# Hybrid SSD and attention layer followed by a routed mixture of experts

A Trainium2 kernel in Tile, and a series of changes to it. Each change is traced through the code, then its result is given.

The kernel projects 512 tokens through SSD and forget-gated attention branches, using float32r high and low parts in three matmuls, and then runs the output projection, norms and router logits in four 128-row blocks. `Mem` hands out 512-column units of large SBUF tiles, and each `Banks` rotates some of the eight PSUM banks. For each of 16 experts, `body` handles tiles of 64 token slots: an indirect DMA gathers half rows from `h2d`, PE computes the up and down products with weights streamed by `Experts`, and an indirect DMA adds the results into `moed`. Tiles beyond the third of an expert go through `over`, and a last layer norm produces `out`. Tile orders engines and DMAs by the tiles they access, while `in_order` pins the program order of PE, VectorE and ScalarE instructions.

## The inputs

The reference program's inputs, by name, type and shape:

~~~text
x: float32 [1, 512, 1024]
c: float32 [1, 1024]
w_mod: float32 [1, 1024, 6144]
b_mod: float32 [1, 6144]
w_in: float32 [1, 1024, 6680]
conv_w: float32 [1, 4, 2048]
conv_b: float32 [1, 2048]
dt_bias: float32 [1, 16]
a_log: float32 [1, 16]
d_skip: float32 [1, 16]
ssd_norm_w: float32 [1, 1024]
forget_b: float32 [1, 8]
w_ssd_o: float32 [1, 1024, 1024]
w_att_o: float32 [1, 512, 1024]
w_o: float32 [1, 1024, 1024]
ln1_g: float32 [1, 1024]
ln1_b: float32 [1, 1024]
w_router_group: float32 [1, 1024, 4]
b_router_group: float32 [1, 4]
w_router_expert: float32 [1, 1024, 16]
b_router_expert: float32 [1, 16]
w_gate: float32 [1, 16, 1024, 512]
w_up: float32 [1, 16, 1024, 512]
w_down: float32 [1, 16, 512, 1024]
ln2_g: float32 [1, 1024]
ln2_b: float32 [1, 1024]
~~~

## The kernel

This version passes the check below. Parts that the changes do not touch are left out, as marked.

~~~python
from contextlib import ExitStack, contextmanager
import concourse.bass as bass
import concourse.tile as tile
from concourse import mybir
from concourse.bass import ds
from concourse.masks import make_identity
from concourse._compat import with_exitstack
F32 = mybir.dt.float32
F32R = mybir.dt.float32r
BF16 = mybir.dt.bfloat16
I32 = mybir.dt.int32
AF = mybir.ActivationFunctionType
ALU = mybir.AluOpType
AX = mybir.AxisListType
P = 128
S = 512
D = 1024
NT = S // P
KT = D // P
FF = 512
NE = 16
ALPHA = 2.0 ** 0.25
EPS = 1e-5
NEG = -1.0e30
BIG = 32768.0
UNIT = 512
EVAC = 400
DUE = 8, 4, 4
H = P // 2
INL = 3
MAXO = 10
class Chunk:
    def __init__(self, mem, tl, u0, n):
        self.mem, self.tl, self.u0, self.n = mem, tl, u0, n
        self.ap = mem.tiles[tl][:, u0 * UNIT:(u0 + n) * UNIT]
    def v(self, *dims):
        n = 1
        for d in dims:
            n *= d
        a = self.ap[:, :n]
        if len(dims) == 1:
            return a
        if len(dims) == 2:
            return a.rearrange("p (a b) -> p a b", b=dims[1])
        return a.rearrange("p (a b c) -> p a b c", b=dims[1], c=dims[2])
    def free(self):
        self.mem.free(self)
class Mem:
    def __init__(self, pool, name, n_units, dtype, per_tile=4, tags=()):
        self.tiles, self.state, self.clock, self.name, self.kept, self.packed = [], [], 0, name, 0, False
        while n_units > 0:
            n = min(per_tile, n_units)
            kw = dict(tag=tags[len(self.tiles)], bufs=1) if len(self.tiles) < len(tags) else {}
            self.tiles.append(pool.tile([P, n * UNIT], dtype, name=f"{name}{len(self.tiles)}", **kw))
            self.state.append([0] * n)
            n_units -= n
    def room(self, n, reserve=0):
        if sum(x is not None for st in self.state for x in st) < n + reserve:
            return False
        return any(None not in st[u:u + n] for st in self.state for u in range(0, len(st) - n + 1, n))
    def alloc(self, n):
        best = None
        for t, st in enumerate(self.state):
            for u in range(0, len(st) - n + 1, n):
                run = st[u:u + n]
                if None in run:
                    continue
                key = (n < 4 and t < self.kept, self.packed and None not in st, max(run), t, u)
                if best is None or key < best:
                    best = key
        if best is None:
            raise RuntimeError(f"{self.name}: no room for {n} units: {self.state}")
        t, u = best[-2:]
        for i in range(u, u + n):
            self.state[t][i] = None
        return Chunk(self, t, u, n)
    def free(self, ch):
        self.clock += 1
        for i in range(ch.u0, ch.u0 + ch.n):
            assert self.state[ch.tl][i] is None
            self.state[ch.tl][i] = self.clock
class Banks:
    def __init__(self, tiles):
        self.tiles, self.i = tiles, 0
    def get(self):
        self.i += 1
        return self.tiles[(self.i - 1) % len(self.tiles)]
@with_exitstack
def hybrid_layer(ctx: ExitStack, tc: tile.TileContext, A, out):
    nc = tc.nc
    cp = ctx.enter_context(tc.tile_pool(name="cp", bufs=1))
    psp = ctx.enter_context(tc.tile_pool(name="psp", bufs=1, space=bass.MemoryType.PSUM))
    banks = [psp.tile([P, 512], F32, name=f"bank{i}") for i in range(8)]
# ... lines 94 to 96 left out
    FM = Mem(cp, "fm", 52, F32)
    RM = Mem(cp, "rm", 48, F32R, tags=[f"both{n}" for n in range(12)])
# ... lines 99 to 103 left out
    rowd = tc.dram_tile([24, S], F32, name="rowd")
    def row_bcast(src, n, off=0):
        return bass.AP(tensor=src.tensor, offset=src.offset + off, ap=[[0, P], [1, n]])
    xts = []
# ... lines 108 to 121 left out
    def load_wdf():
        nc.sync.dma_start(wdf[:, :, 0:16], w_in_k[:, :, 3072:3088])
        nc.sync.dma_start(wdf[:, :, 16:24], w_in_k[:, :, 4624:4632])
    w_mod_k = w_mod.rearrange("(k p) n -> p k n", p=P)
    def mod_load(c0):
        raw = FM.alloc(4)
        nc.sync.dma_start(raw.v(KT, 256), w_mod_k[:, :, c0:c0 + 256])
        return raw
    def mod_pair(j, kh):
        raw = FM.alloc(4)
        for t, c0 in enumerate((D, 0)):
            nc.sync.dma_start(raw.v(4, 512)[:, :, t * 256:(t + 1) * 256],
                              w_mod_k[:, 4 * kh:4 * kh + 4, c0 + j * 256:c0 + (j + 1) * 256])
        return raw
    mod0 = [mod_pair(0, kh) for kh in range(2)]
    ident = cp.tile([P, P], F32, name="ident")
    make_identity(nc, ident)
    itf = cp.tile([P, P], F32, name="itf")
    nc.gpsimd.iota(itf, pattern=[[1, P]], base=0, channel_multiplier=0, allow_small_or_imprecise_dtypes=True)
    pcol = cp.tile([P, 1], F32, name="pcol")
    nc.gpsimd.iota(pcol, pattern=[[1, 1]], base=0, channel_multiplier=1, allow_small_or_imprecise_dtypes=True)
    tri = cp.tile([P, P], F32, name="tri")
    nc.vector.tensor_scalar(tri, itf, pcol, None, op0=ALU.is_ge)
    negm = cp.tile([P, P], F32, name="negm")
    nc.vector.tensor_scalar(negm, itf, pcol, NEG, op0=ALU.is_gt, op1=ALU.mult)
    ones = cp.tile([P, P], F32, name="ones")
    nc.vector.memset(ones, 1.0)
    epsc = cp.tile([P, 1], F32, name="epsc")
    nc.vector.memset(epsc, EPS)
    bias24 = cp.tile([P, 24], F32, name="bias24")
    nc.gpsimd.dma_start(bias24[:, 0:16], row_bcast(A["dt_bias"], 16))
    nc.gpsimd.dma_start(bias24[:, 16:24], row_bcast(A["forget_b"], 8))
    nega = cp.tile([P, 16], F32, name="nega")
    nc.gpsimd.dma_start(nega, row_bcast(A["a_log"], 16))
    dsr = cp.tile([P, 16], F32, name="dsr")
    nc.gpsimd.dma_start(dsr, row_bcast(A["d_skip"], 16))
    dsk = cp.tile([P, 8], F32, name="dsk")
# ... lines 159 to 161 left out
    cols = cp.tile([P, 112], F32, name="cols")
# ... lines 163 to 165 left out
    ctan = cp.tile([P, KT], F32, name="ctan")
    nc.scalar.activation(ctan, cols[:, 0:8], AF.Tanh, scale=0.5)
    cact = cp.tile([P, KT], F32, name="cact")
# ... lines 169 to 175 left out
    def ln_stats(src, name):
        st = cp.tile([P, 2, 6], F32, name=f"st_{name}")
        mv = cp.tile([P, 4], F32, name=f"mv_{name}")
        for hf in range(2):
            nc.vector.bn_stats(st[:, hf, :], src[:, hf * 512:(hf + 1) * 512])
        nc.vector.bn_aggr(mv[:, 0:2], st)
        nc.scalar.activation(mv[:, 2:3], mv[:, 1:2], AF.Sqrt, bias=epsc)
        nc.vector.reciprocal(mv[:, 2:3], mv[:, 2:3])
        return mv
# ... lines 185 to 189 left out
    def split(hi, lo, src):
        ins = nc.scalar.copy(hi, src)
        nc.vector.tensor_tensor(lo, src, hi.bitcast(F32), op=ALU.subtract)
        return ins
    class Stream:
        def __init__(self):
            self.raws, self.parts, self.raw_of = [], [], {}
            self.nload = self.nsplit = self.ntake = 0
            self.load_ahead, self.split_ahead = 3, 2
        def add(self, units, loads, parts):
            for n, part in enumerate(parts):
                self.parts.append((len(self.raws), n == len(parts) - 1) + part)
            self.raws.append((units, loads))
        def load(self, upto, must):
            while self.nload < len(self.raws) and self.nload <= upto:
                units, loads = self.raws[self.nload]
                if self.nload > must and not FM.room(units):
                    return
                raw = FM.alloc(units)
                loads(raw)
                self.raw_of[self.nload] = raw
                self.nload += 1
# ... lines 212 to 234 left out
        def take(self):
            self.pump()
            self.ntake += 1
            r = self.parts[self.ntake - 1][1:]
            self.parts[self.ntake - 1] = (self.parts[self.ntake - 1][0],)
            return r
# ... lines 241 to 244 left out
        def loads(raw):
            r = raw.v(k_tiles, n * P)
            j = 0
            while j < n:
                m = 1
                while j + m < n and offs[j + m] == offs[j] + m * P:
                    m += 1
                ws.issued = nc.sync.dma_start(r[:, :, j * P:(j + m) * P], wk[:, :, offs[j]:offs[j] + m * P])
                j += m
        def view(j):
            return lambda raw: raw.v(k_tiles, n * P)[:, :, j * P:(j + 1) * P]
        u = k_tiles * P // UNIT
        ws.add(u * n, loads, [(u, view(j), (k_tiles, P)) for j in range(n)])
    def rows_of(w, k0, nk):
        return w.rearrange("(k p) n -> p k n", p=P)[:, k0:k0 + nk, :]
    def add_rows(w, k0, nk, n):
        def loads(raw):
            nc.sync.dma_start(raw.v(nk, n), rows_of(w, k0, nk))
        def view(t):
            return lambda raw: raw.v(2, D)[:, t, :]
        ws.add(4, loads, [(2, view(t), (D,)) for t in range(2)])
# ... lines 266 to 282 left out
    class Experts:
        def __init__(self, experts, raws):
            self.src = []
            for wg_, wu_, wd_ in experts:
                self.src += [(rows_of(w, k0, 4), 4, FF) for k0 in (0, 4) for w in (wg_, wu_)]
                self.src += [(rows_of(wd_, k0, 2), 2, D) for k0 in (0, 2)]
            self.raws, self.nload, self.ndrop = raws, 0, 0
        def load(self):
            while self.nload < len(self.src) and self.nload < self.ndrop + len(self.raws):
                src, nk, n = self.src[self.nload]
                nc.sync.dma_start(self.piece(self.nload).rearrange("p (a b) -> p a b", b=n), src)
                self.nload += 1
        def piece(self, n):
            return self.raws[n % len(self.raws)]
        def up(self, e, k):
            assert self.nload >= 6 * e + 4
            return [self.piece(6 * e + 2 * (k // 4) + n)[:, k % 4 * FF:(k % 4 + 1) * FF] for n in range(2)]
        def down(self, e, k):
            assert self.nload >= 6 * e + 6
            return [self.piece(6 * e + 4 + k // 2)[:, k % 2 * D + n * 512:k % 2 * D + (n + 1) * 512]
                    for n in range(2)]
        def drop(self, n):
            self.ndrop += n
            self.load()
    ew = Experts([(wg_all[e], wu_all[e], wd_all[e]) for e in range(NE)], [])
    modc = cp.tile([P, 16], F32, name="modc")
    def mod_sum(raws, accs):
        for k in range(KT):
            for raw, acc in zip(raws, accs):
                r = raw.v(KT, 256)[:, k, :]
                if k == 0:
                    nc.vector.tensor_scalar(acc, r, cact[:, 0:1], None, op0=ALU.mult)
                else:
                    nc.vector.scalar_tensor_tensor(acc, r, cact[:, k:k + 1], acc, op0=ALU.mult, op1=ALU.add)
        for raw in raws:
            raw.free()
    def mm3(pt, whi, wlo, act, nk, ks=None):
        for k in ks if ks is not None else range(nk):
            ah, al = act[k]
            nc.tensor.matmul(pt, whi[:, k, :], ah.ap, start=(k == 0), stop=False)
            nc.tensor.matmul(pt, whi[:, k, :], al.ap, start=False, stop=False)
            nc.tensor.matmul(pt, wlo[:, k, :], ah.ap, start=False, stop=(k == nk - 1))
# ... lines 325 to 368 left out
    def proj(act, nk):
        hi, lo, hv, lv = ws.take()
        pt = mm.get()
        mm3(pt, hv, lv, act, nk)
        hi.free()
        lo.free()
        return pt
# ... lines 376 to 382 left out
    i2 = cp.tile([48, 24], F32, name="i2")
# ... lines 384 to 426 left out
    fo = cp.tile([P, 8], F32, name="fo")
# ... lines 428 to 446 left out
    def row_of(h):
        r = FM.alloc(1)
        nc.gpsimd.dma_start(r.ap, bass.AP(tensor=rowd.tensor, offset=rowd.offset + h * S, ap=[[0, P], [1, S]]))
        return r
# ... lines 451 to 472 left out
    def proj_in():
        return ready.pop(0) if ready else proj(hT, KT)
    for g in range(4):
# ... lines 476 to 536 left out
        for t in range(2):
            j = 2 * g + t
            Ms = []
            E = FM.alloc(1)
            for h in range(2 * j + 2, 2 * j + 4):
                sums_of[h] = row_of(h)
            for hh in range(2):
                h = 2 * j + hh
                M = sums_of.pop(h)
# ... lines 546 to 602 left out
    for j in range(4):
# ... lines 604 to 614 left out
        mxs = cp.tile([P, 2, NT, 2], F32, name=f"mxs{j}")
        fr = [sums_of.pop(16 + 2 * j + hh) for hh in range(2)]
        fm_ = []
        for hh in range(2):
            m = FM.alloc(1)
            nc.vector.tensor_tensor(m.v(NT, P), fr[hh].v(NT, P), negm[:, None, :].to_broadcast([P, NT, P]),
                                    op=ALU.subtract)
            fm_.append(m)
        if j < 3:
            for h in range(18 + 2 * j, 20 + 2 * j):
                sums_of[h] = row_of(h)
        for i in range(NT):
            w = (i + 1) * P
            pss = [sc.get(), sc.get()]
            for (hh, hs), ps in zip(heads, pss):
                nc.tensor.matmul(ps[:, 0:w], q.ap[hs, i * P:(i + 1) * P], kk.ap[hs, 0:w], start=True, stop=True)
            PTs = []
            for (hh, hs), ps in zip(heads, pss):
                L = FM.alloc(1)
                fq = fcs[:, i, 2 * j + hh:2 * j + hh + 1]
                if i:
                    nc.vector.scalar_tensor_tensor(L.ap[:, 0:i * P], ps[:, 0:i * P], fq, fr[hh].ap[:, 0:i * P],
                                                   op0=ALU.add, op1=ALU.subtract)
                nc.vector.scalar_tensor_tensor(L.ap[:, i * P:w], ps[:, i * P:w], fq, fm_[hh].ap[:, i * P:w],
                                               op0=ALU.add, op1=ALU.subtract)
                mx = mxs[:, hh, i, 0:1]
                sm_ = mxs[:, hh, i, 1:2]
                nc.vector.tensor_reduce(mx, L.ap[:, 0:w], axis=AX.X, op=ALU.max, negate=True)
                nc.scalar.activation(L.ap[:, 0:w], L.ap[:, 0:w], AF.Exp, bias=mx, accum_out=sm_)
                nc.vector.reciprocal(sm_, sm_)
                nc.vector.tensor_scalar(L.ap[:, 0:w], L.ap[:, 0:w], sm_, None, op0=ALU.mult)
                pp = tr.get()
                for c in range(i + 1):
                    nc.tensor.transpose(pp[:, c * P:(c + 1) * P], L.ap[:, c * P:(c + 1) * P], ident)
                L.free()
                PT = FM.alloc(1)
                if i % 2:
                    nc.vector.tensor_copy(PT.ap[:, 0:w], pp[:, 0:w])
                else:
                    nc.scalar.copy(PT.ap[:, 0:w], pp[:, 0:w])
                PTs.append(PT)
            for c in range(i + 1):
                for (hh, hs), PT in zip(heads, PTs):
                    nc.tensor.matmul(po[hs, i * P:(i + 1) * P], vt.ap[:, c * P + hh * 64:c * P + hh * 64 + 64],
                                     PT.ap[:, c * P:(c + 1) * P], start=(c == 0), stop=(c == i))
            for PT in PTs:
# ... lines 661 to 667 left out
            t.free()
    mm.tiles = banks[0:3]
    r64c.free()
    br = cp.tile([P, 20], F32, name="br")
    wr = cp.tile([P, KT, 20], F32, name="wr")
    with tc.issue_after(ws.issued.ins):
        nc.sync.dma_start(wr[:, :, 0:4], A["w_router_group"][0].rearrange("(k p) n -> p k n", p=P))
        nc.sync.dma_start(wr[:, :, 4:20], A["w_router_expert"][0].rearrange("(k p) n -> p k n", p=P))
        nc.sync.dma_start(moed[S:S + P, :], x2[0:P, :])
        nc.sync.dma_start(out[0], bass.AP(tensor=A["ln2_b"].tensor, offset=A["ln2_b"].offset, ap=[[0, S], [1, D]]))
        nc.sync.dma_start(br[:, 0:4], row_bcast(A["b_router_group"], 4))
        nc.sync.dma_start(br[:, 4:20], row_bcast(A["b_router_expert"], 16))
    todo = []
    def mod_row(idx, plus, row, col=None):
        def piece(j):
            acc = FM.alloc(1)
            a = acc.v(256)
            mod_sum([mod_load(idx * D + j * 256)], [a])
            bt = acc.ap[0:1, 256:512]
            nc.sync.dma_start(bt, b_mod[0:1, idx * D + j * 256:idx * D + (j + 1) * 256])
            nc.vector.tensor_tensor(a[0:1], a[0:1], bt, op=ALU.add)
            pt = tr.get()
            nc.tensor.matmul(pt[:, 0:256], ones, a, start=True, stop=True)
            if col is not None:
                for t in range(2):
                    nc.tensor.matmul(pt[:, 256 + t:257 + t], a[:, t * P:(t + 1) * P], ones[:, 0:1],
                                     start=True, stop=True)
                nc.vector.tensor_scalar(col[:, 2 * j:2 * j + 2], pt[:, 256:258], plus, None, op0=ALU.add)
            nc.vector.tensor_scalar(row[:, j * 256:(j + 1) * 256], pt[:, 0:256], plus, None, op0=ALU.add)
            acc.free()
        todo.extend((lambda j=j: piece(j)) for j in range(4))
    gt1c, gt2c, sc2c, sh2c = (FM.alloc(2) for _ in range(4))
    gt1, gt2, sc2, sh2 = (c_.v(D) for c_ in (gt1c, gt2c, sc2c, sh2c))
    col2 = cp.tile([P, 2, KT], F32, name="col2")
# ... lines 702 to 705 left out
    def some(due):
        while todo and len(todo) > 16 - due:
            todo.pop(0)()
    ys = []
    for j in range(8):
        pt = proj(gT, KT)
        y = FM.alloc(1)
        nc.scalar.mul(y.ap, pt, 0.5)
        ys.append(y)
        some(DUE[0] * (j + 1) // 8)
# ... lines 716 to 719 left out
    for j in range(4):
        hi, lo = RM.alloc(1), RM.alloc(1)
        nc.scalar.copy(hi.ap, oF[j].ap)
        nc.vector.tensor_tensor(lo.ap, oF[j].ap, hi.ap.bitcast(F32), op=ALU.subtract)
        oF[j].free()
        oT.append((hi, lo))
    ya = []
    for j in range(8):
        pt = proj(oT, 4)
        y = FM.alloc(1)
        nc.scalar.mul(y.ap, pt, 0.5)
        ya.append(y)
        some(DUE[0] + DUE[1] * (j + 1) // 8)
# ... lines 733 to 755 left out
    def rtile(nm, shape, dt=F32):
        if dt is I32:
            return cp.tile(shape, dt, name=f"rt_{nm}")
        n = 1
        for d in shape[1:]:
            n *= d
        w = n if dt is F32 else -(-n // 2)
        a = rtc[0][:, rtc[1]:rtc[1] + w]
        if dt is not F32:
            a = a.bitcast(dt)[:, 0:n]
        rtc[1] += -(-w // 2) * 2
        for ax_ in range(len(shape) - 1, 1, -1):
            a = a.rearrange("p (a b) -> p a b", b=shape[ax_]) if ax_ == len(shape) - 1 else \
                a.rearrange("p (a b) c -> p a b c", b=shape[ax_])
        return a
# ... lines 771 to 816 left out
        def over(a, m):
            return a[:, sl].unsqueeze(2).to_broadcast([P, n, m])
        def first_max(mx, src, t, m):
            nc.vector.tensor_reduce(mx[:, sl], src, axis=AX.X, op=ALU.max)
            if n == 1:
                nc.vector.scalar_tensor_tensor(t[:, sl], src, mx[:, sl], rev[:, None, 0:m], op0=ALU.is_equal,
                                               op1=ALU.mult)
            else:
                nc.vector.tensor_tensor(t[:, sl], src, over(mx, m), op=ALU.is_equal)
                nc.vector.tensor_tensor(t[:, sl], t[:, sl], rev[:, None, 0:m].to_broadcast([P, n, m]), op=ALU.mult)
            nc.vector.tensor_reduce(tmx[:, sl], t[:, sl], axis=AX.X, op=ALU.max)
# ... lines 828 to 847 left out
    def ranks(sl):
        for i in range(sl.start, sl.stop):
            pr = brk[:, i * 20:(i + 1) * 20]
            for c in range(i):
                nc.tensor.matmul(pr, onesb, selb[:, c, :], start=(c == 0), stop=False)
            nc.tensor.matmul(pr, trisb, selb[:, i, :], start=(i == 0), stop=True)
        pr = brk[:, 20 * sl.start:20 * sl.stop].rearrange("p (c n) -> p c n", n=20)
        nc.vector.scalar_tensor_tensor(rk[:, sl], pr,
                                       1.0, selb[:, sl], op0=ALU.add, op1=ALU.mult)
    @contextmanager
    def in_order(engines):
        traced = nc.cur_bb.bb.instructions
        n, prev = len(traced), {}
        yield
        for ins in traced[n:]:
            if ins.engine in engines:
                if ins.engine in prev:
                    tc.add_manual_dep(ins, prev[ins.engine], mybir.DependencyInfo(
                        mybir.DependencyClass.NoSync, mybir.DependencyReason.DATA), reason="in_order")
                prev[ins.engine] = ins.name
    h2s, h2Ts, wps = [None] * NT, [None] * NT, [None] * NT
    def w_o(i):
        wps[i] = [mm2.get(), mm2.get()]
        tsl = slice(i * P, (i + 1) * P)
        for halves in ((0,), (1,)) if i == NT - 1 else ((0, 1),):
            for k in range(KT):
                mh, ml = mg[k]
                wh, wl = wo[k][0:2]
                for sta, mov in ((mh, wh), (mh, wl), (ml, wh)):
                    for hf in halves:
                        nc.tensor.matmul(wps[i][hf], sta.ap[:, tsl], mov.ap[:, hf * 512:(hf + 1) * 512],
                                         start=(k == 0 and sta is mh and mov is wh),
                                         stop=(k == KT - 1 and sta is ml))
    def norms(i):
        r, mv = xrs[i], cp.tile([P, 8], F32, name=f"mv_{i}")
# ... lines 883 to 888 left out
        for n, (dst, gain, bias, acc) in enumerate(((r, ln1g, ln1b, mv[:, 4:5]), (h2, sc2, sh2, None))):
# ... lines 890 to 897 left out
            else:
                nc.vector.scalar_tensor_tensor(dst, h2, v_, bias, op0=ALU.mult, op1=ALU.add)
        nc.gpsimd.dma_start(h2d[i * P:(i + 1) * P, :], h2)
    def transposed(i):
        h2Ts[i] = FM.alloc(2)
        h2T, h2 = h2Ts[i].v(D), h2s[i].v(D)
        for hf in range(2):
            pt = tr.get()
            for k in range(4):
                nc.tensor.transpose(pt[:, k * P:(k + 1) * P], h2[:, (4 * hf + k) * P:(4 * hf + k + 1) * P], ident)
            nc.scalar.copy(h2T[:, hf * 512:(hf + 1) * 512], pt)
        h2s[i].free()
    def logits(i):
        h2T = h2Ts[i].v(D)
        for k in range(KT):
            nc.tensor.matmul(blg[:, i * 20:(i + 1) * 20], h2T[:, k * P:(k + 1) * P], wr[:, k, :],
                             start=(k == 0), stop=(k == KT - 1))
        h2Ts[i].free()
    def keep_x1(i):
        r = xrs[i]
        nc.scalar.mul(r, r, ALPHA)
        nc.gpsimd.dma_start(moed[i * P:(i + 1) * P, :], r)
    ET = mybir.EngineType
    i3, h3 = NT - 1, [slice(hf * 512, (hf + 1) * 512) for hf in range(2)]
    st3 = cp.tile([P, 2, 6], F32, name="st3")
    mv3 = cp.tile([P, 4], F32, name="mv3")
    t3, h23 = [], []
    def stat3():
        nc.vector.bn_aggr(mv3[:, 0:2], st3)
        nc.scalar.activation(mv3[:, 2:3], mv3[:, 1:2], AF.Sqrt, bias=epsc)
        nc.vector.reciprocal(mv3[:, 2:3], mv3[:, 2:3])
    def last_sum():
        t, r = t3[0].v(D), xrs[i3]
        for hf, hs in enumerate(h3):
            nc.vector.tensor_tensor(t[:, hs], wps[i3][hf], gt1[:, hs], op=ALU.mult)
            nc.vector.scalar_tensor_tensor(r[:, hs], r[:, hs], ALPHA, t[:, hs], op0=ALU.mult, op1=ALU.add)
            nc.vector.bn_stats(st3[:, hf, :], r[:, hs])
        stat3()
    def last_norms():
        t, r = t3[0].v(D), xrs[i3]
        for hf, hs in enumerate(h3):
            nc.vector.scalar_tensor_tensor(r[:, hs], r[:, hs], mv3[:, 0:1], ln1g[:, hs], op0=ALU.subtract, op1=ALU.mult)
            nc.vector.scalar_tensor_tensor(r[:, hs], r[:, hs], mv3[:, 2:3], ln1b[:, hs], op0=ALU.mult, op1=ALU.add)
            nc.vector.bn_stats(st3[:, hf, :], r[:, hs])
        stat3()
        nc.vector.scalar_tensor_tensor(mv3[:, 3:4], mv3[:, 0:1], -1.0, mv3[:, 2:3], op0=ALU.mult, op1=ALU.mult)
        for hf, hs in enumerate(h3):
            nc.scalar.activation(t[:, hs], r[:, hs], AF.Identity, bias=mv3[:, 3:4], scale=mv3[:, 2:3])
    def last_h2():
        h23.append(FM.alloc(2))
        h2, h2T = h23[0].v(D), h2Ts[i3].v(D)
        for hf, hs in enumerate(h3):
            pt = tr.get()
            for k in range(4 * hf, 4 * hf + 4):
                nc.tensor.transpose(pt[:, k % 4 * P:(k % 4 + 1) * P], h2T[:, k * P:(k + 1) * P], ident)
            nc.scalar.copy(h2[:, hs], pt)
        nc.gpsimd.dma_start(h2d[i3 * P:(i3 + 1) * P, :], h2)
    def last_logits():
        t = t3[0].v(D)
        h2Ts[i3] = FM.alloc(2)
        h2T = h2Ts[i3].v(D)
        for hf in range(2):
            pt = tr.get()
            for k in range(4 * hf, 4 * hf + 4):
                nc.tensor.transpose(pt[:, k % 4 * P:(k % 4 + 1) * P], t[:, k * P:(k + 1) * P], ident)
            for k in range(4 * hf, 4 * hf + 4):
                nc.scalar.activation(h2T[:, k * P:(k + 1) * P], pt[:, k % 4 * P:(k % 4 + 1) * P], AF.Identity,
                                     bias=col2[:, 1, k:k + 1], scale=col2[:, 0, k:k + 1])
        for k in range(KT):
            nc.tensor.matmul(blg3[:, 0:20], h2T[:, k * P:(k + 1) * P], wr[:, k, :], start=(k == 0), stop=(k == KT - 1))
    bgu, bys, bhid, bix = (banks[0], banks[1], banks[1]), [banks[2], banks[6]], banks[5], banks[7]
    h2d2 = h2d.rearrange("s (h d) -> (s h) d", h=2)
    moed2 = moed.rearrange("s (h d) -> (s h) d", h=2)
    xgs, xTs, sgs, yos, ohs = {}, {}, [], [], []
    hidT = []
    def setup_experts():
        for c_ in (gt1c, sc2c, sh2c):
            c_.free()
        FM.packed = True
        for e, t in ((0, 0), (0, 1), (1, 0), (1, 1), (0, 2)):
            xgs[e, t] = FM.alloc(1).ap
            xTs[e, t] = FM.alloc(1).ap
        xgs[1, 2], xTs[1, 2] = xgs[0, 2], xTs[0, 2]
        sgs.extend(FM.alloc(1).ap for _ in range(2))
        yos.extend(FM.alloc(1).ap for _ in range(2))
        hidT.append(FM.alloc(1).v(4, H))
        for _ in range(3):
            a = FM.alloc(1).ap.bitcast(BF16)
            ohs.extend(a[:, n * 512:(n + 1) * 512].rearrange("p (c s) -> p c s", s=P) for n in range(2))
        for a in (*(xgs[e, t] for e, t in ((0, 0), (0, 1), (1, 0), (1, 1), (0, 2))), *sgs):
            nc.gpsimd.memset(a, 0.0)
        while FM.room(4):
            ew.raws.append(FM.alloc(4).ap)
        ew.raws.append(xrc[1].ap)
        ew.load()
    ixs = [[rtile(f"ix{e}{t}", [P, 1], I32) for t in range(INL)] for e in range(3)]
    gws = [[rtile(f"gw{e}{t}", [P, 1]) for t in range(INL)] for e in range(3)]
    ixl = [rtile(f"ixl{e}", [P, 1], I32) for e in range(2)]
    gwl = [rtile(f"gwl{e}", [P, 1]) for e in range(2)]
    rkx = rtile("rkx", [P, NT])
    def onehots(oh, ranks, slots):
        for c in range(NT):
            nc.vector.tensor_scalar(oh[:, c, :], slots, ranks[:, c:c + 1], None, op0=ALU.is_equal)
    def tokens(oh, au, ix, gw, xg, n0=0, n1=5, at=128):
        pi = bix[:, at + n0:at + n1]
        nc.tensor.matmul(pi, onesb, bigb[:, n0:n1], start=True, stop=False)
        for c in range(NT):
            nc.tensor.matmul(pi, oh[:, c, :], au(c)[:, n0:n1], start=False, stop=(c == NT - 1))
        if n0 == 0:
            nc.vector.tensor_scalar(ix, bix[:, at:at + 1], bix[:, at + 1:at + 2], half, op0=ALU.add, op1=ALU.add)
            nc.gpsimd.indirect_dma_start(out=xg, out_offset=None, in_=h2d2,
                                         in_offset=bass.IndirectOffsetOnAxis(ap=ix[:, 0:1], axis=0),
                                         bounds_check=2 * S - 1, oob_is_err=False)
        if n1 == 5:
            nc.vector.tensor_reduce(gw, bix[:, at + 2:at + 5], axis=AX.X, op=ALU.add)
    def oh_of(e, t):
        return ohs[t if e or t == 2 else 3 + t]
    def tile_ranks(e, t):
        onehots(oh_of(e, t), rk[:, :, e], itbs[t])
    def tile_tokens(e, t, n0=0, n1=5):
        tokens(oh_of(e, t), lambda c: aux[:, c, e, :], ixs[e % 3][t], gws[e % 3][t], xgs[e % 2, t], n0, n1,
               128 + 8 * (e % 2 * 3 + t))
    def x_columns(xg, xT):
        pt = tr.get()
        for b in range(4):
            nc.tensor.transpose(pt[:, b * P:(b + 1) * P], xg[:, b * P:(b + 1) * P], ident)
        nc.scalar.copy(xT, pt)
    def gates_of_all():
        ge = rtile("ge", [P, NT, 4])
        nc.vector.tensor_tensor(ge, lgg, gm.unsqueeze(2).to_broadcast([P, NT, 4]), op=ALU.subtract)
        nc.scalar.activation(ge, ge, AF.Exp)
        gp, ew, p1, p2 = (rtile(n, [P, NT]) for n in ("gp", "ew", "p1", "p2"))
        nc.vector.tensor_tensor(ew, m2c, m1c, op=ALU.subtract)
        nc.scalar.activation(ew, ew, AF.Exp)
        nc.vector.tensor_tensor(oh2, selb[:, :, 0:16], oh1, op=ALU.subtract)
        nc.vector.tensor_reduce(gp, ge, axis=AX.X, op=ALU.add)
        nc.vector.scalar_tensor_tensor(p1, ew, 1.0, gp, op0=ALU.add, op1=ALU.mult)
        nc.vector.reciprocal(p1, p1)
        nc.vector.tensor_tensor(p2, p1, ew, op=ALU.mult)
        nc.vector.tensor_tensor(oh1, oh1, p1.unsqueeze(2).to_broadcast([P, NT, 16]), op=ALU.mult)
        nc.vector.tensor_tensor(oh2, oh2, p2.unsqueeze(2).to_broadcast([P, NT, 16]), op=ALU.mult)
        gates = rtile("gates", [P, NT, 16])
        nc.vector.tensor_tensor(gates, oh1, oh2, op=ALU.add)
        for t in range(3):
            nc.vector.tensor_copy(aux[:, :, :, 2 + t], gates)
            if t < 2:
                nc.vector.tensor_tensor(gates, gates, aux[:, :, :, 2 + t], op=ALU.subtract)
    NB = S // H - INL
    cnt = rtile("cnt", [P, 16])
    cnti = rtile("cnti", [P, 17], I32)
    ext = rtile("ext", [P, NB, 16])
    nov = rtile("nov", [P, 1])
    pc = banks[1][:, 0:20]
    def counts(c0, c1):
        for c in range(c0, c1):
            nc.tensor.matmul(pc, onesb, selb[:, c, :], start=(c == 0), stop=(c == NT - 1))
    def over_counts():
        nc.vector.tensor_copy(cnt, pc[:, 0:16])
        nc.vector.tensor_copy(cnti[:, 0:16], cnt)
        for b in range(NB):
            nc.vector.tensor_scalar(ext[:, b, :], cnt, float((b + INL) * H) + 0.5, None, op0=ALU.is_gt)
        nc.vector.tensor_reduce(nov, ext, axis=AX.XY, op=ALU.add)
        nc.vector.tensor_copy(cnti[:, 16:17], nov)
    jk = FM.alloc(2)
    t3.append(FM.alloc(2))
    first3, last1 = slice(0, NT - 1), slice(NT - 1, NT)
    with in_order((ET.PE, ET.DVE, ET.Activation)):
        for i in range(NT):
            w_o(i)
            if i in (1, 2):
                norms(i - 1)
                keep_x1(i - 1)
        norms(2)
        keep_x1(2)
        for hi, lo in mg:
            hi.free()
            lo.free()
        for t in wo:
            t[0].free()
            t[1].free()
        for st_ in RM.state:
            st_[:] = [None] * 4
        BM = Mem(cp, "bm", 48, F32, tags=[f"both{n}" for n in range(12)])
        while BM.room(4):
            ew.raws.append(BM.alloc(4).ap)
        ew.raws.append(xrc[0].ap)
        ew.load()
        jk.free()
        transposed(0)
        transposed(1)
        last_sum()
        logits(0)
        transposed(2)
        logits(1)
        logits(2)
        last_norms()
        ew.raws.append(ln1c.ap)
        ew.load()
        route(first3)
        last_logits()
        keep_x1(i3)
        ranks(first3)
        counts(0, NT - 1)
        last_h2()
        for c_ in (t3[0], h23[0], h2Ts[i3]):
            c_.free()
        setup_experts()
# ... lines 1105 to 1108 left out
        for e, t in early:
            tile_ranks(e, t)
            tile_tokens(e, t, 0, 2)
        over_counts()
        for t in range(2):
            x_columns(xgs[0, t], xTs[0, t])
        gates_of_all()
        nc.vector.tensor_copy(gt2[H:P, 0:512], gt2[H:P, 512:1024])
    gt2h = gt2[:, 0:512]
    def up(strm, e, xT, bank):
        for k in range(KT):
            for n, w in enumerate(strm.up(e, k)):
                nc.tensor.matmul(bank[n * H:(n + 1) * H], xT[:, (2 * (k % 4) + k // 4) * H:(2 * (k % 4) + k // 4 + 1) * H],
                                 w, start=(k == 0), stop=(k == KT - 1))
    def hidden(bank, sg):
        nc.scalar.activation(sg[H:P], bank[0:H], AF.Silu)
        nc.vector.tensor_tensor(sg[H:P], sg[H:P], bank[H:P], op=ALU.mult)
    def hidden_columns(sg):
        for t in range(4):
            nc.tensor.transpose(bhid[:, t * P:(t + 1) * P], sg[:, t * P:(t + 1) * P], ident)
        nc.vector.tensor_copy(hidT[0], bhid.rearrange("p (k s) -> p k s", s=P)[:, :, H:P])
    def down(strm, e, bank):
        for k in range(4):
            for n, w in enumerate(strm.down(e, k)):
                nc.tensor.matmul(bank[n * H:(n + 1) * H], hidT[0][:, k, :], w, start=(k == 0), stop=(k == 3))
    def add(bank, yo, ix, gw):
        nc.vector.scalar_tensor_tensor(yo, bank, gw, gt2h, op0=ALU.mult, op1=ALU.mult)
        nc.gpsimd.indirect_dma_start(out=moed2, in_=yo, in_offset=None, compute_op=ALU.add,
                                     out_offset=bass.IndirectOffsetOnAxis(ap=ix[:, 0:1], axis=0),
                                     bounds_check=2 * S - 1, oob_is_err=False)
    def body(e, t):
        bank, by, yo, sg = bgu[t], bys[t % 2], yos[t % 2], sgs[t % 2]
        with in_order((ET.PE, ET.DVE, ET.Activation)):
            if t == 0:
                if e + 2 < NE:
                    for u in range(2):
                        tile_ranks(e + 2, u)
                tile_ranks(e, 2)
            if t == 1:
                tile_tokens(e, 2)
            up(ew, e, xTs[e % 2, t], bank)
            if e == 0 and t == 0:
                for e_, t_ in early:
                    tile_tokens(e_, t_, 2, 5)
            hidden(bank, sg)
            nc.vector.tensor_copy(ixl[e % 2], ixs[e % 3][t])
            nc.vector.tensor_copy(gwl[e % 2], gws[e % 3][t])
            if t:
                down(ew, e, by)
                add(by, yo, ixs[e % 3][t - 1], gws[e % 3][t - 1])
            elif e:
                down(ew, e - 1, by)
                add(by, yo, ixl[1 - e % 2], gwl[1 - e % 2])
                ew.drop(2)
            if t == 0 and e + 1 < NE:
                for u in range(2):
                    x_columns(xgs[1 - e % 2, u], xTs[1 - e % 2, u])
            if t == 1:
                x_columns(xgs[e % 2, 2], xTs[e % 2, 2])
            hidden_columns(sg)
            if t == 0 and e + 2 < NE:
                for u in range(2):
                    tile_tokens(e + 2, u)
    n_toks = [nc.values_load(cnti[0:1, e:e + 1], min_val=0, max_val=S) for e in range(NE)]
    n_over = nc.values_load(cnti[0:1, 16:17], min_val=0, max_val=MAXO)
    n_raw = len(ew.raws)
    assert n_raw >= 18
    for e in range(NE):
        body(e, 0)
        with tc.If(n_toks[e] > H):
            body(e, 1)
            with tc.If(n_toks[e] > 2 * H):
                body(e, 2)
        if e + 1 < NE:
            ew.drop(4)
    down(ew, NE - 1, bys[0])
    add(bys[0], yos[0], ixl[(NE - 1) % 2], gwl[(NE - 1) % 2])
    spare = [ew.piece(6 * (NE - 3) + n) for n in range(18)]
    ms, gs = ([spare[6 + 2 * a + i // 2][:, i % 2 * D:(i % 2 + 1) * D] for i in range(NT)] for a in range(2))
    ln2g = spare[10][:, 0:D]
    nc.sync.dma_start(ln2g, row_bcast(A["ln2_g"], D))
    rtc[:] = spare[10][:, D:2 * D], 0
    cum, own, start_ = (rtile(n, [P, 16]) for n in ("cum", "own", "start"))
    done, ohe = (rtile(n, [P, MAXO, 16]) for n in ("done", "ohe"))
    oe, ob = (rtile(n, [P, MAXO]) for n in ("oe", "ob"))
    oei = rtile("oei", [P, MAXO], I32)
    rkt = rtile("rkt", [P, NT, 16])
    auxt = rtile("auxt", [P, NT, 5, 16])
    auxf = rtile("auxf", [P, NT, 5])
    auxc = rtile("auxc", [P, NT, 5], BF16)
    def over_tables():
        nc.vector.tensor_reduce(own, ext.rearrange("p b e -> p e b"), axis=AX.X, op=ALU.add)
        nc.vector.tensor_copy(cum, own)
        for e in range(1, 16):
            nc.vector.tensor_tensor(cum[:, e:e + 1], cum[:, e:e + 1], cum[:, e - 1:e], op=ALU.add)
        nc.vector.tensor_tensor(start_, cum, own, op=ALU.subtract)
        nc.vector.tensor_tensor(done, cum[:, None, :].to_broadcast([P, MAXO, 16]),
                                itf[:, 0:MAXO].unsqueeze(2).to_broadcast([P, MAXO, 16]), op=ALU.is_le)
# ... lines 1207 to 1210 left out
        nc.vector.tensor_reduce(ob, done, axis=AX.X, op=ALU.add)
        nc.vector.tensor_tensor(ob, itf[:, 0:MAXO], ob, op=ALU.subtract)
        nc.vector.tensor_scalar(ob, ob, float(H), float(INL * H), op0=ALU.mult, op1=ALU.add)
        nc.vector.tensor_scalar(oe, oe, 15.0, None, op0=ALU.min)
        nc.vector.tensor_copy(oei, oe)
    def over(t):
        if t == 0:
            over_tables()
        e_reg = nc.sync.value_load(oei[0:1, t:t + 1], min_val=0, max_val=NE - 1)
        strm = Experts([[w[ds(e_reg, 1)].rearrange("e k n -> (e k) n") for w in (wg_all, wu_all, wd_all)]], spare[0:6])
        strm.load()
        nc.vector.tensor_tensor(rkt, rk[:, :, 0:16], ohe[:, t:t + 1, :].to_broadcast([P, NT, 16]), op=ALU.mult)
        nc.vector.tensor_reduce(rkx, rkt, axis=AX.X, op=ALU.add)
        nc.vector.tensor_scalar(rkx, rkx, ob[:, t:t + 1], None, op0=ALU.subtract)
        for c in range(NT):
            nc.vector.tensor_tensor(auxt[:, c], aux[:, c].rearrange("p e s -> p s e"),
                                    ohe[:, t:t + 1, :].to_broadcast([P, 5, 16]), op=ALU.mult)
        nc.vector.tensor_reduce(auxf, auxt, axis=AX.X, op=ALU.add)
        nc.vector.tensor_copy(auxc, auxf)
        onehots(ohs[0], rkx, itb)
        tokens(ohs[0], lambda c: auxc[:, c, :], ixs[0][0], gws[0][0], xgs[0, 0])
        x_columns(xgs[0, 0], xTs[0, 0])
        up(strm, 0, xTs[0, 0], bgu[0])
        hidden(bgu[0], sgs[0])
        hidden_columns(sgs[0])
        down(strm, 0, bys[1])
        add(bys[1], yos[1], ixs[0][0], gws[0][0])
    with ExitStack() as nest:
        for t in range(MAXO):
            nest.enter_context(tc.If(n_over > t))
            over(t)
    for i in range(NT):
        nc.sync.dma_start(ms[i], moed[i * P:(i + 1) * P, :])
    for i in range(NT):
        mv = ln_stats(ms[i], f"y{i}")
        nc.vector.tensor_scalar(mv[:, 3:4], mv[:, 0:1], -1.0, None, op0=ALU.mult)
        nc.vector.scalar_tensor_tensor(gs[i], ms[i], mv[:, 3:4], ln2g, op0=ALU.add, op1=ALU.mult)
        nc.scalar.mul(gs[i], gs[i], mv[:, 2:3])
        nc.gpsimd.dma_start(out[0, i * P:(i + 1) * P, :], gs[i], accum_op=ALU.add)
_INS = ['x', 'c', 'w_mod', 'b_mod', 'w_in', 'conv_w', 'conv_b', 'dt_bias', 'a_log', 'd_skip', 'ssd_norm_w',
        'forget_b', 'w_ssd_o', 'w_att_o', 'w_o', 'ln1_g', 'ln1_b', 'w_router_group', 'b_router_group',
        'w_router_expert', 'b_router_expert', 'w_gate', 'w_up', 'w_down', 'ln2_g', 'ln2_b']
def kernel(**inputs):
    import numpy as _np
    import concourse.bacc as _bacc
    import concourse.tile as _tile
    from concourse import mybir as _mybir
    from concourse.bass_utils import run_bass_kernel_spmd as _run
    nc = _bacc.Bacc("TRN2", target_bir_lowering=False, num_devices=1)
    arrays, args = {}, {}
    for name in _INS:
        a = _np.ascontiguousarray(inputs[name])
        arrays[f"in_{name}"] = a
        args[name] = nc.dram_tensor(f"in_{name}", a.shape, _mybir.dt.from_np(a.dtype), kind="ExternalInput").ap()
    out = nc.dram_tensor("out_0", (1, S, D), F32, kind="ExternalOutput").ap()
    with _tile.TileContext(nc) as tc:
        hybrid_layer(tc, args, out)
    r = _run(nc, [arrays], core_ids=[0])
    return r.results[0]["out_0"]
~~~

## The check

Each version is built for the chip and then run in the instruction-level simulator with its race detector on. The run must end, and the outputs must be finite and agree with the reference within bounds. A version can fail by a data race (a PSUM bank conflict among them), a semaphore race, a deadlock, NaN or inf, wrong values, a read of memory that it has not written, or a refusal by the build. The simulator fills memory that was never written with NaN and refuses most reads of bytes that still belong to an earlier tile. Tile gives a tile its slot at its first write; tiles of one tag take their slots in the order in which the code first writes them, while other ready work may be reordered; a deadlock over slots is found when the kernel is built.

## Change 1, to the kernel above

~~~diff
--- before.py
+++ after.py
@@ -674,7 +674,6 @@
         nc.sync.dma_start(wr[:, :, 0:4], A["w_router_group"][0].rearrange("(k p) n -> p k n", p=P))
         nc.sync.dma_start(wr[:, :, 4:20], A["w_router_expert"][0].rearrange("(k p) n -> p k n", p=P))
         nc.sync.dma_start(moed[S:S + P, :], x2[0:P, :])
-        nc.sync.dma_start(out[0], bass.AP(tensor=A["ln2_b"].tensor, offset=A["ln2_b"].offset, ap=[[0, S], [1, D]]))
         nc.sync.dma_start(br[:, 0:4], row_bcast(A["b_router_group"], 4))
         nc.sync.dma_start(br[:, 4:20], row_bcast(A["b_router_expert"], 16))
     todo = []
@@ -951,7 +950,7 @@
             for k in range(4 * hf, 4 * hf + 4):
                 nc.tensor.transpose(pt[:, k % 4 * P:(k % 4 + 1) * P], h2T[:, k * P:(k + 1) * P], ident)
             nc.scalar.copy(h2[:, hs], pt)
-        nc.gpsimd.dma_start(h2d[i3 * P:(i3 + 1) * P, :], h2)
+            nc.scalar.dma_start(h2d[i3 * P:(i3 + 1) * P, hs], h2[:, hs])
     def last_logits():
         t = t3[0].v(D)
         h2Ts[i3] = FM.alloc(2)
@@ -970,22 +969,25 @@
     moed2 = moed.rearrange("s (h d) -> (s h) d", h=2)
     xgs, xTs, sgs, yos, ohs = {}, {}, [], [], []
     hidT = []
+    kinds = (0, 0), (0, 1), (1, 0), (1, 1), (0, 2)
+    def clear_early(BM):
+        for et in kinds:
+            xgs[et] = BM.alloc(1).ap
+        sgs.extend(BM.alloc(1).ap for _ in range(2))
+        for a in (*xgs.values(), *sgs):
+            nc.gpsimd.memset(a, 0.0)
     def setup_experts():
         for c_ in (gt1c, sc2c, sh2c):
             c_.free()
         FM.packed = True
-        for e, t in ((0, 0), (0, 1), (1, 0), (1, 1), (0, 2)):
-            xgs[e, t] = FM.alloc(1).ap
-            xTs[e, t] = FM.alloc(1).ap
+        for et in kinds:
+            xTs[et] = FM.alloc(1).ap
         xgs[1, 2], xTs[1, 2] = xgs[0, 2], xTs[0, 2]
-        sgs.extend(FM.alloc(1).ap for _ in range(2))
         yos.extend(FM.alloc(1).ap for _ in range(2))
         hidT.append(FM.alloc(1).v(4, H))
         for _ in range(3):
             a = FM.alloc(1).ap.bitcast(BF16)
             ohs.extend(a[:, n * 512:(n + 1) * 512].rearrange("p (c s) -> p c s", s=P) for n in range(2))
-        for a in (*(xgs[e, t] for e, t in ((0, 0), (0, 1), (1, 0), (1, 1), (0, 2))), *sgs):
-            nc.gpsimd.memset(a, 0.0)
         while FM.room(4):
             ew.raws.append(FM.alloc(4).ap)
         ew.raws.append(xrc[1].ap)
@@ -1078,6 +1080,8 @@
         for st_ in RM.state:
             st_[:] = [None] * 4
         BM = Mem(cp, "bm", 48, F32, tags=[f"both{n}" for n in range(12)])
+        BM.packed = True
+        clear_early(BM)
         while BM.room(4):
             ew.raws.append(BM.alloc(4).ap)
         ew.raws.append(xrc[0].ap)
@@ -1185,8 +1189,9 @@
     add(bys[0], yos[0], ixl[(NE - 1) % 2], gwl[(NE - 1) % 2])
     spare = [ew.piece(6 * (NE - 3) + n) for n in range(18)]
     ms, gs = ([spare[6 + 2 * a + i // 2][:, i % 2 * D:(i % 2 + 1) * D] for i in range(NT)] for a in range(2))
-    ln2g = spare[10][:, 0:D]
+    ln2g, ln2b = spare[10][:, 0:D], spare[11][:, 0:D]
     nc.sync.dma_start(ln2g, row_bcast(A["ln2_g"], D))
+    nc.sync.dma_start(ln2b, row_bcast(A["ln2_b"], D))
     rtc[:] = spare[10][:, D:2 * D], 0
     cum, own, start_ = (rtile(n, [P, 16]) for n in ("cum", "own", "start"))
     done, ohe = (rtile(n, [P, MAXO, 16]) for n in ("done", "ohe"))
@@ -1241,12 +1246,20 @@
             over(t)
     for i in range(NT):
         nc.sync.dma_start(ms[i], moed[i * P:(i + 1) * P, :])
-    for i in range(NT):
-        mv = ln_stats(ms[i], f"y{i}")
-        nc.vector.tensor_scalar(mv[:, 3:4], mv[:, 0:1], -1.0, None, op0=ALU.mult)
-        nc.vector.scalar_tensor_tensor(gs[i], ms[i], mv[:, 3:4], ln2g, op0=ALU.add, op1=ALU.mult)
-        nc.scalar.mul(gs[i], gs[i], mv[:, 2:3])
-        nc.gpsimd.dma_start(out[0, i * P:(i + 1) * P, :], gs[i], accum_op=ALU.add)
+    mvs = [cp.tile([P, 4], F32, name=f"mv_y{i}") for i in range(NT)]
+    with in_order((ET.DVE, ET.Activation)):
+        nc.scalar.activation(mvs[0][:, 3:4], epsc, AF.Sqrt)
+        for i in range(NT):
+            st = cp.tile([P, 2, 6], F32, name=f"st_y{i}")
+            mv = mvs[i]
+            for hf in range(2):
+                nc.vector.bn_stats(st[:, hf, :], ms[i][:, hf * 512:(hf + 1) * 512])
+            nc.vector.bn_aggr(mv[:, 0:2], st)
+            nc.scalar.activation(mv[:, 2:3], mv[:, 1:2], AF.Sqrt, bias=epsc)
+            nc.vector.scalar_tensor_tensor(gs[i], ms[i], mv[:, 0:1], ln2g, op0=ALU.subtract, op1=ALU.mult)
+            nc.vector.reciprocal(mv[:, 2:3], mv[:, 2:3])
+            nc.vector.scalar_tensor_tensor(gs[i], gs[i], mv[:, 2:3], ln2b, op0=ALU.mult, op1=ALU.add)
+            nc.sync.dma_start(out[0, i * P:(i + 1) * P, :], gs[i])
 _INS = ['x', 'c', 'w_mod', 'b_mod', 'w_in', 'conv_w', 'conv_b', 'dt_bias', 'a_log', 'd_skip', 'ssd_norm_w',
         'forget_b', 'w_ssd_o', 'w_att_o', 'w_o', 'ln1_g', 'ln1_b', 'w_router_group', 'b_router_group',
         'w_router_expert', 'b_router_expert', 'w_gate', 'w_up', 'w_down', 'ln2_g', 'ln2_b']
~~~

The change drops the `ln2_b` prefill of `out` and the accumulating store, adds `ln2b` from `spare[11]` before a plain store, splits the `h2d` store in `last_h2`, and moves `xgs` and `sgs` into `BM`. Two things are to be checked: whether `xgs` and `sgs` are zeroed before use and share no bytes with `ew.raws`, and whether `spare[11]` has no other use while it holds `ln2b`.

`clear_early(BM)` takes seven single units with `BM.packed = True`. The key in `alloc` prefers a tile that already holds a `None`, so they fill four units of tile 0 and three of tile 1. `nc.gpsimd.memset` writes all seven, ahead of `tile_tokens` and `hidden`, and Tile orders these accesses of one tile. The tags `both0` and `both1` make the memsets wait until the `RM` tiles in those slots are released, and the last printed readers of `RM`, in `w_o`, are traced before. `while BM.room(4)` then finds only tiles 2 to 11 whole, so the ten entries it gives `ew.raws` share no bytes with `xgs` or `sgs`.

`spare[11]` is piece 78 + 11 = 89, the last `down` piece of expert 14. Its last reader is `down(ew, e - 1, by)` in `body(15, 0)`, traced before the `ln2b` load. `nload` stops at 96 and the assert holds `n_raw` to at least 18, so the 18 spares are distinct and piece 89 is not overwritten. `over` streams through `spare[0:6]`, `ms` and `gs` take 6 to 9, `ln2g` and `rtc` take 10, and the last `down` reads 16 and 17.

Four plain stores of 128 rows then write all 512 rows of `out`, with `ln2b` added once.

Verdict: it passes the check.

Result: the version passed the check.

## Change 2, on top of change 1

~~~diff
--- before.py
+++ after.py
@@ -26,7 +26,7 @@
 UNIT = 512
 EVAC = 400
 DUE = 8, 4, 4
-H = P // 2
+H, Q = P // 2, P // 4
 INL = 3
 MAXO = 10
 class Chunk:
@@ -1047,6 +1047,7 @@
     NB = S // H - INL
     cnt = rtile("cnt", [P, 16])
     cnti = rtile("cnti", [P, 17], I32)
+    fewi = rtile("fewi", [P, INL * 16], I32)
     ext = rtile("ext", [P, NB, 16])
     nov = rtile("nov", [P, 1])
     pc = banks[1][:, 0:20]
@@ -1060,6 +1061,8 @@
             nc.vector.tensor_scalar(ext[:, b, :], cnt, float((b + INL) * H) + 0.5, None, op0=ALU.is_gt)
         nc.vector.tensor_reduce(nov, ext, axis=AX.XY, op=ALU.add)
         nc.vector.tensor_copy(cnti[:, 16:17], nov)
+        for t in range(INL):
+            nc.vector.tensor_scalar(fewi[:, t * 16:(t + 1) * 16], cnt, float(t * H + Q) + 0.5, None, op0=ALU.is_lt)
     jk = FM.alloc(2)
     t3.append(FM.alloc(2))
     first3, last1 = slice(0, NT - 1), slice(NT - 1, NT)
@@ -1124,12 +1127,28 @@
             for n, w in enumerate(strm.up(e, k)):
                 nc.tensor.matmul(bank[n * H:(n + 1) * H], xT[:, (2 * (k % 4) + k // 4) * H:(2 * (k % 4) + k // 4 + 1) * H],
                                  w, start=(k == 0), stop=(k == KT - 1))
+    def up_few(strm, e, xT, bank):
+        for k in range(KT):
+            at = (2 * (k % 4) + k // 4) * H
+            for n, w in enumerate(strm.up(e, k)):
+                for hf in range(2):
+                    o = n * H + hf * Q
+                    nc.tensor.matmul(bank[o:o + Q, 0:256], xT[:, at:at + Q], w[:, hf * 256:(hf + 1) * 256],
+                                     start=(k == 0), stop=(k == KT - 1), tile_position=(0, o))
     def hidden(bank, sg):
         nc.scalar.activation(sg[H:P], bank[0:H], AF.Silu)
         nc.vector.tensor_tensor(sg[H:P], sg[H:P], bank[H:P], op=ALU.mult)
-    def hidden_columns(sg):
-        for t in range(4):
-            nc.tensor.transpose(bhid[:, t * P:(t + 1) * P], sg[:, t * P:(t + 1) * P], ident)
+    def hidden_columns(sg, is_few=None):
+        with ExitStack() as arms:
+            if is_few is not None:
+                with tc.If(is_few > 0) as few:
+                    for t in range(4):
+                        o = H + t // 2 * Q
+                        nc.tensor.matmul(bhid[:, t * P + H:t * P + H + Q], sg[:, t % 2 * P:(t % 2 + 1) * P],
+                                         ident[:, o:o + Q], start=True, stop=True)
+                arms.enter_context(few.Else())
+            for t in range(4):
+                nc.tensor.transpose(bhid[:, t * P:(t + 1) * P], sg[:, t * P:(t + 1) * P], ident)
         nc.vector.tensor_copy(hidT[0], bhid.rearrange("p (k s) -> p k s", s=P)[:, :, H:P])
     def down(strm, e, bank):
         for k in range(4):
@@ -1142,7 +1161,8 @@
                                      bounds_check=2 * S - 1, oob_is_err=False)
     def body(e, t):
         bank, by, yo, sg = bgu[t], bys[t % 2], yos[t % 2], sgs[t % 2]
-        with in_order((ET.PE, ET.DVE, ET.Activation)):
+        engines = ET.PE, ET.DVE, ET.Activation
+        with in_order(engines):
             if t == 0:
                 if e + 2 < NE:
                     for u in range(2):
@@ -1150,7 +1170,11 @@
                 tile_ranks(e, 2)
             if t == 1:
                 tile_tokens(e, 2)
+        with tc.If(few_of[t][e] > 0) as few:
+            up_few(ew, e, xTs[e % 2, t], bank)
+        with few.Else():
             up(ew, e, xTs[e % 2, t], bank)
+        with in_order(engines):
             if e == 0 and t == 0:
                 for e_, t_ in early:
                     tile_tokens(e_, t_, 2, 5)
@@ -1169,12 +1193,15 @@
                     x_columns(xgs[1 - e % 2, u], xTs[1 - e % 2, u])
             if t == 1:
                 x_columns(xgs[e % 2, 2], xTs[e % 2, 2])
-            hidden_columns(sg)
+        hidden_columns(sg, few_of[t][e])
+        with in_order(engines):
             if t == 0 and e + 2 < NE:
                 for u in range(2):
                     tile_tokens(e + 2, u)
     n_toks = [nc.values_load(cnti[0:1, e:e + 1], min_val=0, max_val=S) for e in range(NE)]
     n_over = nc.values_load(cnti[0:1, 16:17], min_val=0, max_val=MAXO)
+    few_of = [[nc.values_load(fewi[0:1, t * 16 + e:t * 16 + e + 1], engines=(ET.PE,), min_val=0, max_val=1)
+               for e in range(NE)] for t in range(INL)]
     n_raw = len(ew.raws)
     assert n_raw >= 18
     for e in range(NE):
~~~

The change adds a PE-only branch on `few_of` that, for tiles of at most `Q` tokens, runs `up_few` in four array column tiles and a matching `hidden_columns` arm. Two things are to be checked: whether stale columns of `bank` and `bhid` read on that path never reach a real token's result, and whether each `start` in `up_few` clears only its own group's bits.

`fewi` is 1 when `cnt` is below `t * H + Q` + 0.5, so such a tile's tokens sit in slots 0 to 31. `up_few` writes columns 0:256 of all four quadrants of `bank`; the stale columns 256:512, which earlier matmuls filled, end in `sg[H:P, 256:512]`, which the few arm never reads. There, `ident[:, 64:96]` picks hidden columns 0:256 for t = 0, 1, and `ident[:, 96:128]` picks 256:512 for t = 2, 3.

The arm fills 32 of the 64 columns per block that `tensor_copy` reads. The stale rest becomes `hidT[0][:, k, 32:64]`, and in `down` each stationary column makes only its own output row. Slots 32 to 63 get no one-hot term in `tokens`, and `bounds_check=2 * S - 1, oob_is_err=False` is there to drop rows without a token.

The groups of `up_few` start at partitions 0, 32, 64 and 96, each 32 high. The Trainium skill's PSUM page says a first matmul clears bits only in the quadrants it writes, so each `start=(k == 0)` clears one group's quadrant in the first of its eight matmuls.

Verdict: it passes the check.

Result: the version passed the check.

## Change 3, on top of change 2

~~~diff
--- before.py
+++ after.py
@@ -1144,8 +1144,8 @@
                 with tc.If(is_few > 0) as few:
                     for t in range(4):
                         o = H + t // 2 * Q
-                        nc.tensor.matmul(bhid[:, t * P + H:t * P + H + Q], sg[:, t % 2 * P:(t % 2 + 1) * P],
-                                         ident[:, o:o + Q], start=True, stop=True)
+                        nc.tensor.transpose(bhid[:, t * P + H:t * P + H + Q], sg[o:o + Q, t % 2 * P:(t % 2 + 1) * P],
+                                            ident[o:o + Q, o:o + Q])
                 arms.enter_context(few.Else())
             for t in range(4):
                 nc.tensor.transpose(bhid[:, t * P:(t + 1) * P], sg[:, t * P:(t + 1) * P], ident)
~~~

The change replaces the four full-height selection matmuls in the few arm of `hidden_columns` with transposes of `Q`-row slices of `sg` against `ident[o:o+Q, o:o+Q]`. Two things are to be checked: whether operands starting at partition `o` are legal and give the same columns of `bhid`, and whether transposes in different row groups never write the bank of `bhid` at the same time.

`o` is 64 for t = 0, 1 and 96 for t = 2, 3, and both operands start there with `Q` = 32 rows, which are legal row positions of the array. The block `ident[o:o + Q, o:o + Q]` is a 32×32 identity, so column j of the output is row o + j of `sg`. These are the columns that the selection matmuls gave.

A 32-row operand occupies one row tile instead of all 128 rows. The first two transposes run in the row tile at 64, the last two in the one at 96. All four write `bhid`, which is `banks[5]`, across partitions 0 to 127. The Trainium skill's PSUM page states that different row tiles cannot access one bank at the same time, and that software must order them.

Between t = 1, writing columns 192:224, and t = 2, writing columns 320:352, the loop has only PE program order. No other engine's result stands between them, so no wait separates them. The array may run both row tiles together, and their 32-column writes collide in every quadrant of bank 5. A chip raises its PSUM collision error here too.

Verdict: it fails with a data race.

Result: the version failed with a data race.

~~~text
PsumBankConflict: PSUM bank conflict (core 0): PE WRITE(bank5_66) and the earlier PE WRITE(bank5_66) both use PSUM bank 5, partitions 0-31, and nothing orders them: the earlier instruction is PE instruction #2432 and engine PE is only synchronized with PE instructions through #2425. PSUM collision: two Tensor Engine matmuls from different row tiles (stationary operands at SBUF partitions 64 and 96, tiling mode 32x128) write the same PSUM bank quadrant (partitions 0-127 and 0-127) without ordering. The PE array runs different row tiles of one tiling mode concurrently; on trn2 this is NRT error 1004 (PSUM_COLLISION) at 4 or more fp32 columns per matmul and silently wrong sums at 1-2 columns. Order the two with a semaphore wait, or put them on different banks. (neuron-cc's scheduler fences such pairs, in a pass concourse does not run; Tile serializes the accesses to each PSUM bank.)
[cut]
~~~

## Change 4, to the kernel above

~~~diff
--- before.py
+++ after.py
@@ -674,7 +674,6 @@
         nc.sync.dma_start(wr[:, :, 0:4], A["w_router_group"][0].rearrange("(k p) n -> p k n", p=P))
         nc.sync.dma_start(wr[:, :, 4:20], A["w_router_expert"][0].rearrange("(k p) n -> p k n", p=P))
         nc.sync.dma_start(moed[S:S + P, :], x2[0:P, :])
-        nc.sync.dma_start(out[0], bass.AP(tensor=A["ln2_b"].tensor, offset=A["ln2_b"].offset, ap=[[0, S], [1, D]]))
         nc.sync.dma_start(br[:, 0:4], row_bcast(A["b_router_group"], 4))
         nc.sync.dma_start(br[:, 4:20], row_bcast(A["b_router_expert"], 16))
     todo = []
@@ -995,6 +994,10 @@
     ixl = [rtile(f"ixl{e}", [P, 1], I32) for e in range(2)]
     gwl = [rtile(f"gwl{e}", [P, 1]) for e in range(2)]
     rkx = rtile("rkx", [P, NT])
+    zerob, itg = rtile("zerob", [P, P], BF16), rtile("itg", [P, P], BF16)
+    slot = [rtile(f"slot{hf}", [P, P]) for hf in range(2)]
+    ixg, mvr = rtile("ixg", [P, 1], I32), rtile("mvr", [P, NT, 5])
+    ixf = rtile("ixf", [P, 1])
     def onehots(oh, ranks, slots):
         for c in range(NT):
             nc.vector.tensor_scalar(oh[:, c, :], slots, ranks[:, c:c + 1], None, op0=ALU.is_equal)
@@ -1043,21 +1046,25 @@
             if t < 2:
                 nc.vector.tensor_tensor(gates, gates, aux[:, :, :, 2 + t], op=ALU.subtract)
     NB = S // H - INL
-    cnt = rtile("cnt", [P, 16])
-    cnti = rtile("cnti", [P, 17], I32)
+    cnt = rtile("cnt", [P, 20])
+    cnti = rtile("cnti", [P, 18], I32)
     ext = rtile("ext", [P, NB, 16])
     nov = rtile("nov", [P, 1])
+    one = rtile("one", [P, 2])
     pc = banks[1][:, 0:20]
     def counts(c0, c1):
         for c in range(c0, c1):
             nc.tensor.matmul(pc, onesb, selb[:, c, :], start=(c == 0), stop=(c == NT - 1))
     def over_counts():
-        nc.vector.tensor_copy(cnt, pc[:, 0:16])
-        nc.vector.tensor_copy(cnti[:, 0:16], cnt)
+        nc.vector.tensor_copy(cnt, pc)
+        nc.vector.tensor_copy(cnti[:, 0:16], cnt[:, 0:16])
         for b in range(NB):
-            nc.vector.tensor_scalar(ext[:, b, :], cnt, float((b + INL) * H) + 0.5, None, op0=ALU.is_gt)
+            nc.vector.tensor_scalar(ext[:, b, :], cnt[:, 0:16], float((b + INL) * H) + 0.5, None, op0=ALU.is_gt)
         nc.vector.tensor_reduce(nov, ext, axis=AX.XY, op=ALU.add)
         nc.vector.tensor_copy(cnti[:, 16:17], nov)
+        nc.vector.tensor_scalar(one[:, 0:1], nov, 0.5, None, op0=ALU.is_le)
+        nc.vector.tensor_scalar(one[:, 1:2], cnt[:, 19:20], P + 0.5, one[:, 0:1], op0=ALU.is_le, op1=ALU.mult)
+        nc.vector.tensor_copy(cnti[:, 17:18], one[:, 1:2])
     jk = FM.alloc(2)
     t3.append(FM.alloc(2))
     first3, last1 = slice(0, NT - 1), slice(NT - 1, NT)
@@ -1131,20 +1138,27 @@
         for k in range(4):
             for n, w in enumerate(strm.down(e, k)):
                 nc.tensor.matmul(bank[n * H:(n + 1) * H], hidT[0][:, k, :], w, start=(k == 0), stop=(k == 3))
+    def weigh(bank, yo, gw):
+        nc.vector.scalar_tensor_tensor(yo, bank, gw, gt2h, op0=ALU.mult, op1=ALU.mult)
     def add(bank, yo, ix, gw):
-        nc.vector.scalar_tensor_tensor(yo, bank, gw, gt2h, op0=ALU.mult, op1=ALU.mult)
+        weigh(bank, yo, gw)
         nc.gpsimd.indirect_dma_start(out=moed2, in_=yo, in_offset=None, compute_op=ALU.add,
                                      out_offset=bass.IndirectOffsetOnAxis(ap=ix[:, 0:1], axis=0),
                                      bounds_check=2 * S - 1, oob_is_err=False)
-    def body(e, t):
+    def body(e, t, rows=None):
         bank, by, yo, sg = bgu[t], bys[t % 2], yos[t % 2], sgs[t % 2]
+        if rows:
+            by = bys[0]
         with in_order((ET.PE, ET.DVE, ET.Activation)):
             if t == 0:
                 if e + 2 < NE:
                     for u in range(2):
                         tile_ranks(e + 2, u)
-                tile_ranks(e, 2)
-            if t == 1:
+                if not rows:
+                    tile_ranks(e, 2)
+            if rows:
+                rows.start(e, t)
+            elif t == 1:
                 tile_tokens(e, 2)
             up(ew, e, xTs[e % 2, t], bank)
             if e == 0 and t == 0:
@@ -1153,19 +1167,29 @@
             hidden(bank, sg)
             nc.vector.tensor_copy(ixl[e % 2], ixs[e % 3][t])
             nc.vector.tensor_copy(gwl[e % 2], gws[e % 3][t])
-            if t:
-                down(ew, e, by)
-                add(by, yo, ixs[e % 3][t - 1], gws[e % 3][t - 1])
-            elif e:
-                down(ew, e - 1, by)
-                add(by, yo, ixl[1 - e % 2], gwl[1 - e % 2])
-                ew.drop(2)
+            summed = rows and (t or e > rows.first)
+            if t or e:
+                down(ew, e if t else e - 1, by)
+                ix, gw = (ixs[e % 3][t - 1], gws[e % 3][t - 1]) if t else (ixl[1 - e % 2], gwl[1 - e % 2])
+                if summed:
+                    weigh(by, yo, gw)
+                else:
+                    add(by, yo, ix, gw)
+                if not t:
+                    ew.drop(2)
             if t == 0 and e + 1 < NE:
-                for u in range(2):
-                    x_columns(xgs[1 - e % 2, u], xTs[1 - e % 2, u])
-            if t == 1:
+                x_columns(xgs[1 - e % 2, 0], xTs[1 - e % 2, 0])
+                if rows:
+                    hidden_columns(sg)
+                x_columns(xgs[1 - e % 2, 1], xTs[1 - e % 2, 1])
+            if t == 1 and not rows:
                 x_columns(xgs[e % 2, 2], xTs[e % 2, 2])
-            hidden_columns(sg)
+            if not rows or t or e + 1 == NE:
+                hidden_columns(sg)
+            if rows:
+                if summed:
+                    rows.sum(yo)
+                rows.slots(t)
             if t == 0 and e + 2 < NE:
                 for u in range(2):
                     tile_tokens(e + 2, u)
~~~

The change removes the `ln2_b` prefill of `out`, adds several `rtile` buffers, widens `cnt` and `cnti`, splits `weigh` from `add`, and gives `body` an optional `rows` argument. Two things are to be checked: whether `body` without `rows` issues the same work in the same order as before, and whether every row of `out` holds defined data before the closing accumulating DMA reads it.

With `rows` left at `None`, `summed` is `None`, so `add(by, yo, ix, gw)` runs whenever `t or e` holds. `ix, gw` is `ixs[e % 3][t - 1]` with its gate for t above 0, and `ixl[1 - e % 2]` with its gate otherwise; `ew.drop(2)` still follows only for t = 0. The two `x_columns` calls stay adjacent because `hidden_columns` between them needs `rows`, and `not rows` runs it afterwards. `tile_ranks(e, 2)` and `tile_tokens(e, 2)` keep their places. `body` therefore issues the earlier work in the earlier order.

`out` was written by the removed `nc.sync.dma_start(out[0], ...)` and is next touched by the closing loop, which this diff leaves alone: `nc.gpsimd.dma_start(out[0, i * P:(i + 1) * P, :], gs[i], accum_op=ALU.add)`. Each of its four DMAs reads 128 rows that no printed line has written. They hold the simulator's NaN fill, so the sum is NaN in all 512 rows.

`gs[i]` carries no `ln2_b` either. On a chip the result would be old HBM contents plus an unbiased norm.

Verdict: it produces NaN or inf.

Result: the version produced NaN or inf.

~~~text
output 0 (1, 512, 1024): relative error nan (under 2e-2 is asked for); farthest at (0, 0, 0): nan for -1.7505955696105957; 524288 of 524288 elements are not finite
~~~
